# A change to a kernel

A Trainium2 kernel in raw Bass. Each change is traced through the code before it is run; then its result is given, and at the end why.

## The inputs

From the reference program:

~~~python
D_MODEL = 1024
BATCH = 1
SEQ = 256
DEPTH = 1
GRID_W = 64
CTX_LEN = 256
N_BRANCH = 3
D_BR = D_MODEL // 2
HY_ORDER = 2
HY_BANDS = 16
HY_POS_DIM = 1 + 2 * HY_BANDS
HY_FILTER_HID = 64
HY_DECAY_SLOW = 3.07
HY_DECAY_FAST = 15.35
FN_GROUPS = 4
FN_GROUP_W = D_BR // FN_GROUPS
ML_HEADS = 4
ML_HD = D_BR // ML_HEADS
ML_CHUNK = 128
ML_FGATE_LO = 3.0
ML_FGATE_HI = 6.0
P_HY = 3 * D_BR
P_FN = D_BR
P_ML = 4 * D_BR
P_MLG = 4 * ML_HEADS
P_GATE = N_BRANCH * D_MODEL
OFF_FN = P_HY
OFF_ML = OFF_FN + P_FN
OFF_MLG = OFF_ML + P_ML
OFF_GATE = OFF_MLG + P_MLG
P_TOT = OFF_GATE + P_GATE
MOE_GROUPS = 4
MOE_PER_GROUP = 4
MOE_EXPERTS = MOE_GROUPS * MOE_PER_GROUP
MOE_TOPK = 2
EXPERT_HID = D_MODEL // 4
EPS = 1e-6
DEPTH_2 = 2
HEAD_DIM = 64
D_MIX = D_MODEL
A_HEADS = (3 * D_MIX) // (8 * HEAD_DIM)
A_WIDTH = A_HEADS * HEAD_DIM
IDX_HEADS = 4
IDX_DIM = HEAD_DIM
DSA_TOPK_MAX = 256
B_HEADS = D_MIX // (4 * HEAD_DIM)
B_QK_DIM = HEAD_DIM // 2
B_WIDTH = B_HEADS * HEAD_DIM
def setup_inputs(seed=0):
    out = dict(first_inputs(seed))
    for name, value in second_inputs(seed + 1).items():
        if name != "x":
            out[name + "_2"] = value
    return out
def setup_inputs(seed=0):
    import zlib
    import numpy as np
    out = dict(_drawn_inputs(seed))
    spreads = {}
    factors = {'norm1_w': 3.059,
     'norm2_w': 5.322,
     'hy_f_freq': 3.845,
     'ml_conv_b': 8.0,
     'ml_norm_w': 5.69,
     'moe_rg_b': 8.0,
     'moe_re_b': 8.0,
     'diff_lambda_2': 3.7,
     'diff_subln_2': 8.0,
     'g_attn_2': 6.464,
     'g_ffn_2': 5.451,
     'g_final_2': 5.578}
    for name, (base, spread) in spreads.items():
        noise = np.random.default_rng([zlib.crc32(name.encode()), seed]).standard_normal(out[name].shape)
        drawn = base * np.exp(spread * noise) if base else spread * noise
        out[name] = __import__('jax').numpy.asarray(drawn.astype(out[name].dtype))
    for name, factor in factors.items():
        out[name] = (out[name] * factor).astype(out[name].dtype)
    return out
~~~

## The kernel

This version passes the check below. Parts that the changes do not touch are left out, as marked.

~~~python
import math
from contextlib import ExitStack
import concourse.bass as bass
import numpy as np
from concourse import mybir
F32 = mybir.dt.float32
I32 = mybir.dt.int32
ALU = mybir.AluOpType
ACT = mybir.ActivationFunctionType
AX = mybir.AxisListType
P = 128
T = 256
NT = T // P
D = 1024
KD = D // P
DBR = D // 2
NBR = DBR // P
NH = 4
# ... lines 19 to 26 left out
E2 = 8
A_H, B_H, C_H, HD = 6, 4, 6, 64
# ... lines 29 to 39 left out
CONST = {}
# ... lines 41 to 44 left out
    CONST[_n] = (_at, _w)
    _at += _w
NTABLE = _at
NCONST = NTABLE
NEARLY, NFILTER = CONST["cs"][0], CONST["ict"][0]
# ... lines 50 to 91 left out
def shape_constants():
    blob = np.zeros((P, NTABLE), np.float32)
# ... lines 94 to 116 left out
    sel = np.zeros((P, NH, P))
    for h in range(NH):
        sel[h, h] = sel[32 + h, h] = -1.0
# ... lines 120 to 141 left out
NROW = 2 * NA - 4
# ... lines 143 to 168 left out
CAP, NB = 96, 3
MOE_WIDTHS = {"moe1": (4 * E1H,), "moe2": (1024, 1024, 768)}
MOE_JOBS = {"moe1": G1, "moe2": E2}
# ... lines 172 to 230 left out
PLAN = unit_plan()
# ... lines 232 to 247 left out
R_PJ, R_FM, R_SM, R_PT, R_IX, R_SEL, R_ROT = 0, 5512, 10376, 12424, 13448, 13960, 14480
R_SG, R_AT = 0, 512
R_AS, R_AR = 6144, 12288
R_MG, R_MA, R_MT, R_YA, R_HE, R_SE, R_ST, R_YE, R_IOTA, R_MW, R_YB, R_ROW = 0, 2048, 4096, 6144, 8192, 9728, 9920, 10944, 11968, 12096, 12288, 14400
# ... lines 252 to 258 left out
JOBS = [(br, h0, n, qb) for br, h0, n in (("B", 0, 4), ("B", 4, 4), ("A", 0, 4), ("A", 4, 2), ("C", 0, 4), ("C", 4, 2))
# ... lines 260 to 269 left out
def build(nc, A, blob_in, out):
    with ExitStack() as ctx:
        def sb(name, shape, dt=F32):
            return ctx.enter_context(nc.sbuf_tensor(name, shape, dt))
        sems = {}
        def sem(name):
            if name not in sems:
                sems[name] = ctx.enter_context(nc.semaphore(name))
            return sems[name]
        ring = sb("ring", [P, NS, SLOT])
        blob = sb("blob", [P, NCONST])
        colv = sb("colv", [P, NCOL])
        x = sb("x", [P, NT, D])
        xn = sb("xn", [P, NT * D])
        hT = sb("hT", [P, KD, T])
        late = sb("late", [P, 2 * D])
        grow = sb("grow", [P, 2, D])
# ... lines 287 to 292 left out
        rw = sb("rw", [P, KD, 32])
# ... lines 294 to 300 left out
        gac = sb("gac", [P, 8])
        kn = sb("kn", [P, 8])
        st = sb("st", [P, 16])
        comb = sb("comb", [P, NT, E1 + 4])
# ... lines 305 to 310 stand in the diff
        en = sb("en", [P, 16])
        dn = sb("dn", [P, 16])
        posi = sb("posi", [P, NT], I32)
        posf = sb("posf", [P, NT])
# ... lines 315 to 320 left out
        ps = ctx.enter_context(nc.psum_tensor("ps", [P, 8, 512], F32))
        def const(name, n=P):
            o, w = CONST[name]
            return blob[0:n, o:o + w]
# ... lines 325 to 336 left out
        ident = const("ident")
# ... lines 338 to 342 left out
        wmlg = grow[:, 1, 768:1024].rearrange("p (k n) -> p k n", k=KD)
# ... lines 344 to 356 left out
        xn2 = xn[:, :].rearrange("p (b n) -> p b n", b=NT)
# ... lines 358 to 360 left out
        quad_full = [sem(f"quad{s}_full") for s in range(4)]
        quads = ring[:, :, :].rearrange("p s n -> p (s n)").rearrange("p (s n) -> p s n", s=4)
        cell_full = [sem(f"cell{c}_full") for c in range(NCELL)]
        cells = ring[:, :, :].rearrange("p s n -> p (s n)").rearrange("p (c n) -> p c n", c=NCELL)
# ... lines 365 to 371 stand in the diff
        one_head = [rowv[:, :].rearrange("p (h n) -> p h n", h=4), late[:, 0:D].rearrange("p (h n) -> p h n", h=4)]
        def pq(b, o, ri):
            at_ = R_PQ[b, o] + ri * DBR
            return arena[:, at_:at_ + DBR]
        def sq(b, o, ri):
            at_ = R_SQ + o * 2048 + b * 1024 + ri * DBR
# ... lines 378 to 383 stand in the diff
            def enter(entry):
                s, free, _ = entry
                if free:
                    sp.wait_ge(used, free)
                return s
            def columns(s, src, width, of=ring, ready=full):
                dst = of[:, s, 0:KD * width].rearrange("p (k n) -> p k n", k=KD)
                for a, b in ((0, 3), (3, 6), (6, 8)):
                    sp.dma_start(dst[:, a:b, :], src[a * P:b * P, :].rearrange("(k p) n -> p k n", p=P)).then_inc(ready[s], 16)
            def chunk(s, wg, wu, wd):
                for i, w in enumerate((wg, wu)):
# ... lines 395 to 398 left out
            def straight(name, j):
# ... lines 400 to 403 left out
                if name == "ada0":
                    columns(s, A["ada_w"][0, :, h], 512, quads, quad_full)
                elif name == "ada1":
                    columns(s, A["w_ada_2"][0, :, h], 512, quads, quad_full)
                elif name == "ada2":
                    columns(s, A["w_ada_2"][1, :, h], 512)
                elif name == "in1":
                    columns(s, A["w_in"][0, :, IN1_COLS[j]:IN1_COLS[j] + 512], 512, quads, quad_full)
                elif name == "out1":
                    columns(s, A["w_out"][0, :, h], 512)
                elif name.startswith("in2"):
                    o, w = IN2_COLS[j]
                    columns(s, A["w_in_2"][int(name[-1]), :, o:o + w], w)
                elif name.startswith("out2"):
                    columns(s, A["w_out_2"][int(name[-1]), :, h], 512)
                elif name == "ff":
                    chunk(s, A["w_ff_gate_2"][0, :, c], A["w_ff_up_2"][0, :, c], A["w_ff_down_2"][0, c, :])
                else:
                    gate_and_branch(s, j)
            def gate_and_branch(s, j):
                k, half = MERGE_ORDER[j // 2], j % 2
                src = A["w_in"][0, :, GATE0 + (2 * k + half) * 512:GATE0 + (2 * k + half + 1) * 512]
                dst = ring[:, s, 0:4096].rearrange("p (k n) -> p k n", k=KD)
                for a in (0, 4):
                    sp.dma_start(dst[:, a:a + 4, :],
                                 src[a * P:(a + 4) * P, :].rearrange("(k p) n -> p k n", p=P)).then_inc(full[s], 16)
                sp.dma_start(ring[:, s, 4096:SLOT].rearrange("p (k n) -> p k n", k=NBR),
                             A["w_branch"][0, k, :, half * 512:(half + 1) * 512].rearrange("(k p) n -> p k n", p=P)
# ... lines 432 to 435 left out
            g1, u1, d1 = A["moe_w_gate"][0], A["moe_w_up"][0], A["moe_w_down"][0]
            g2, u2, d2 = A["w_exp_gate_2"][0], A["w_exp_up_2"][0], A["w_exp_down_2"][0]
            def gate_up_cell(name, step, k):
# ... lines 439 to 442 left out
                for i, (w1, w2) in enumerate(((g1, g2), (u1, u2))):
                    dst = cells[:, cell, i * width:(i + 1) * width]
                    if name == "moe1":
                        sp.dma_start(dst.rearrange("p (e n) -> p e n", e=4),
                                     w1[4 * job:4 * job + 4, rows, :].rearrange("e p n -> p e n")).then_inc(cell_full[cell], 16)
                    else:
                        sp.dma_start(dst, w2[job, rows, base:base + width]).then_inc(cell_full[cell], 16)
            def down_cell(name, step, m):
# ... lines 451 to 453 left out
                dst = cells[:, cell, :].rearrange("p (r n) -> p r n", r=2)
                base = 1024 * c
                for r in range(2):
                    if name == "moe1":
# ... lines 458 to 460 left out
                    sp.dma_start(dst[:, r, :], src).then_inc(cell_full[cell], 16)
# ... lines 462 to 470 left out
            moe_cells("moe1")
# ... lines 472 to 475 left out
            moe_cells("moe2")
            for b in range(NT):
                sp.wait_ge(sem("y_final"), b + 1)
                sp.dma_start(out[0, b * P:(b + 1) * P, :], xn2[:, b, :]).then_inc(sem("stored"), 16)
            sp.wait_ge(sem("stored"), 16 * NT)
        @block.gpsimd
        def _(pool):
# ... lines 483 to 490 stand in the diff
            pool.dma_start(rb1[:, 4:20], A["moe_re_b"][0].partition_broadcast(P)).then_inc(sem("rows_in"), 16)
            pool.dma_start(rw[:, :, 0:4], A["moe_rg_w"][0].rearrange("(k p) n -> p k n", p=P)).then_inc(sem("rows_in"), 16)
            pool.dma_start(rw[:, :, 4:20], A["moe_re_w"][0].rearrange("(k p) n -> p k n", p=P)).then_inc(sem("rows_in"), 16)
            pool.dma_start(subln[:, :, :].rearrange("p a b -> p (a b)"),
                           A["diff_subln_2"].rearrange("a b -> (a b)").partition_broadcast(P)).then_inc(sem("rows_in"), 16)
# ... lines 496 to 507 stand in the diff
                with pool.If(over > 0):
# ... lines 509 to 514 stand in the diff
                            dst = region((R_YA, R_YB)[t_], NT, D)[:, b, :]
                            pool.indirect_dma_start(dst, None, rows_of[name][:, :],
                                                    bass.IndirectOffsetOnAxis(ap=rowi[:, 2 * t_ + b:2 * t_ + b + 1], axis=0)
                                                    ).then_inc(sem(f"{name}_rows"), 16)
                pool.drain()
        @block.tensor
        def _(pe):
            mm = nc.tensor.matmul
            def busy(n, bank, at=0):
                for _ in range(n):
                    mm(ps[:, bank, at:at + T], const("ones"), blob[:, 0:T], start=True, stop=True)
# ... lines 526 to 537 left out
            def ada_columns(g):
                pe.wait_ge(sem("strip_in"), STRIPS_1 + g + 1)
                rows = region(R_AR, 512)
                for m in range(4):
                    last = mm(ps[:, 2, 16 * g + m:16 * g + m + 13:4], rows[:, m * P:(m + 1) * P], ident[:, 0:P:32],
# ... lines 543 to 565 left out
            def strip_columns(i):
# ... lines 567 to 580 left out
                for m in range(4):
                    if i == LAST_STRIP:
                        dst = ps[:, 3, o + m:o + m + 4 * NROW - 3:4]
                    else:
                        dst = ps[:, 3, o + n * m:o + n * m + n]
# ... lines 586 to 680 left out
            def norm_of_filters():
# ... lines 682 to 684 left out
                for o in range(2):
                    for g, (b, ri) in enumerate((b, ri) for b in range(NT) for ri in range(2)):
# ... lines 687 to 693 left out
            def spectrum(i):
# ... lines 695 to 699 left out
                    pe.wait_ge(sem("spectra_tables_in"), 16)
                for m in range(NT):
                    for b in range(NT):
                        last = mm(ps[:, 6 + m, :], const2(("cs", "ss")[ri])[:, b, m * P:(m + 1) * P], pq(b, o, ri),
# ... lines 704 to 710 stand in the diff
                            k = 2 * g + r
                            last = mm(ps[32 * g:32 * g + 32, 4, i * T:(i + 1) * T], wmlg[:, k, :], src[:, k, :],
                                      start=r == 0, stop=r == 1)
# ... lines 714 to 720 stand in the diff
            def gate_columns():
                pe.wait_ge(sem("ml_ready"), 3)
                for sbk in range(4):
                    nc.tensor.transpose(ps[:, 5, sbk * 64:(sbk + 1) * 64], gi[:, sbk * P:(sbk + 1) * P], ident[0:64, 0:64])
                for b in range(NT):
                    last = nc.tensor.transpose(ps[:, 4, b * 64:(b + 1) * 64], gf[:, T + b * P:T + (b + 1) * P], ident[0:64, 0:64])
# ... lines 727 to 756 left out
            def ml_turn():
                pe.wait_ge(sem("ml_ready"), 4)
                for c in range(NH):
                    for b in range(NT):
                        last = nc.tensor.transpose(ps[:, 6 + c // 2, (c % 2) * T + b * P:(c % 2) * T + (b + 1) * P],
                                                   vt[:, b, c * P:(c + 1) * P], ident)
# ... lines 763 to 969 left out
            def moe_mm(name, i):
                steps, jobs, (gu, dn) = moe_steps(name), MOE_JOBS[name], PLAN[name]
                final = len(MOE_WIDTHS[name]) - 1
                sel, selT, ye = region(R_SE, NT, CAP), region(R_ST, T)[0:CAP], region(R_YE, D)[0:CAP]
                he, actT, actT8 = region(R_HE, 2, KD, CAP), region(R_MT, 2, 4, T), region(R_MT, 8, T)
                per_e = 4 if name == "moe1" else 1
                pe.wait_ge(sem("masks"), i + 1)
                for b in range(NT):
                    for s_ in range(b + 1):
                        last = mm(ps[:, 3, 128 + b * 16:128 + b * 16 + jobs], const2("upto")[:, s_, b * P:(b + 1) * P],
                                  msk[:, s_, 0:jobs], start=s_ == 0, stop=s_ == b)
# ... lines 981 to 994 left out
                def down(m, entry, rows, blocks, bank, opens, closes, count):
                    cell = entry[0]
                    pe.wait_ge(cell_full[cell], count)
                    for r in range(2):
                        o = (2 * m + r) * 32
                        for t_ in range(blocks):
                            for q in range(4):
                                last = mm(ps[32 * q:32 * q + 32, bank + t_ // 2, (t_ % 2) * 256:(t_ % 2 + 1) * 256],
                                          rows[:, t_, o:o + 32], cells[:, cell, r * D + q * 256:r * D + (q + 1) * 256],
                                          start=opens and r == 0 and t_ % 2 == 0,
                                          stop=closes and r == 1 and (t_ % 2 == 1 or t_ == blocks - 1))
# ... lines 1006 to 1015 stand in the diff
                    if name == "moe1" and j == 0:
                        pe.wait_ge(sem("weighted"), 1)
                    for t_ in range(NB if name == "moe1" else 0):
                        for q in range(4):
                            o = T + per_e * t_
                            for b in range(NT):
                                last = mm(ps[32 * q:32 * q + 32, x0 + 2, o:o + per_e], sel[:, b, 32 * t_:32 * t_ + 32],
                                          comb[:, b, per_e * j:per_e * (j + 1)], start=b == 0, stop=b == NT - 1)
                    last.then_inc(sem(f"{name}_gathered"), 1)
# ... lines 1025 to 1028 left out
                def small():
                    gather(0, 3)
                    gathered = 1
                    for s in range(len(steps) + 1):
                        a0, x0 = 3 * (s % 2), 3 * ((s + 1) % 2)
                        if s == 0:
                            busy(3, a0)
                        elif s == len(steps) and name == "moe1":
                            busy(5, a0)
                        pe.wait_ge(sem(f"{name}_he"), 2 * gathered)
                        job, c, width = steps[s] if s < len(steps) else (jobs, 0, 0)
                        if s < len(steps):
                            for k in range(KD):
                                e = gu[s][k]
                                gate_up(k, e, width // 4, NB, he[:, job % 2], a0, DMA2 * e[2])
                                if k == 5 and c == final and job + 1 < jobs:
                                    if s:
                                        pe.wait_ge(sem(f"{name}_actT"), NB * s)
                                    gather(job + 1, x0)
# ... lines 1048 to 1059 left out
                    pe.wait_ge(sem(f"{name}_ye"), 2 * jobs)
                    for p in range(4):
                        spread(p)
                    if name == "moe1":
                        busy(26, 4)
                def large_weights():
                    pe.wait_ge(sem("weighted"), i + 1)
                    for t_ in range(8):
                        for q in range(4):
                            n = per_e * jobs
                            last = mm(ps[32 * q:32 * q + 32, 0, t_ * n:(t_ + 1) * n],
                                      ident[:, 32 * (t_ % 4):32 * (t_ % 4) + 32], comb[:, t_ // 4, 0:n], start=True, stop=True)
# ... lines 1072 to 1129 left out
            for l in range(2):
# ... lines 1131 to 1289 left out
                def turn_rows(ks, bank):
                    for i, k in enumerate(ks):
                        for b in range(NT):
                            last = nc.tensor.transpose(ps[:, bank, i * T + b * P:i * T + (b + 1) * P], xn2[:, b, k * P:(k + 1) * P], ident)
# ... lines 1294 to 1321 left out
                        pe.wait_ge(sem("yT_late"), l + 1)
                out_proj(f"out2_{l}", hT, rows_turned)
                turn(f"f{l}", fill=(0, 6))
                if l == 0:
# ... lines 1326 to 1332 stand in the diff
            moe_mm("moe2", 1)
        @block.scalar
        def _(act):
            ac = nc.scalar.activation
            def sqrt_of(i, width, src, dst):
                act.wait_ge(sem("ms"), i)
                ac(dst, src, ACT.Sqrt).then_inc(sem("std"), 1)
            def row_std(src, b, at, scale=1.0):
                ac(region(R_MA, D), src[:, b, :], ACT.Square, scale=scale, accum_out=st[:, at + b:at + b + 1])
                act.drain()
                ac(st[:, at + 2 + b:at + 3 + b], st[:, at + b:at + b + 1], ACT.Sqrt, scale=1.0 / D, bias=const("eps")
                   ).then_inc(sem("row_std"), 1)
            def block_stds(c, again=False):
                ac(warm[:, :], const("ones")[:, 0:1], ACT.Sqrt)
                for b in range(NT):
                    act.wait_ge(sem("block_in"), NT * c + b + 1)
                    row_std(x, b, 0)
                    if again:
                        act.wait_ge(sem("row_scaled"), b + 1)
                        row_std(xn2, b, 8, st[:, 4 + b:5 + b])
            act.dma_start(colv[:, :], A["columns"][:, :]).then_inc(sem("cols_in"), 16)
            act.dma_start(blob[:, 0:NEARLY], blob_in[:, 0:NEARLY]).then_inc(sem("ident_in"), 16)
            act.dma_start(h_flat[0:64, 0:NFILT], A["filter"][:, :]).then_inc(sem("filter_in"), 16)
            act.dma_start(x[:, :, :], A["x"][0].rearrange("(b p) d -> p b d", p=P)).then_inc(sem("x_in"), 16)
            act.dma_start(fw3, A["hy_f_w3"][0]).then_inc(sem("w3_in"), 16)
            act.dma_start(late[:, :].rearrange("p (b d) -> p b d", b=NT),
                          A["ctx"][0].rearrange("(b p) d -> p b d", p=P)).then_inc(sem("ctx_in"), 16)
            act.dma_start(blob[:, NEARLY:NFILTER], blob_in[:, NEARLY:NFILTER]).then_inc(sem("spectra_tables_in"), 16)
            def turned(n, dst, gain, shift, bank=4):
                act.wait_ge(sem("turned"), 2 * n)
                for k in range(KD // 2, KD):
                    last = ac(dst[:, k, :], ps[:, bank + k // 2, (k % 2) * T:(k % 2 + 1) * T], ACT.Identity,
# ... lines 1365 to 1375 left out
            for i, name in enumerate(("c", "c_ctx", "c_2")):
# ... lines 1377 to 1397 left out
            def z_in(name, half):
                p = PASSES.index(name)
                act.wait_ge(*half_done(sem, p, half))
                dst, b0 = targets[name]
# ... lines 1402 to 1492 left out
            def moe_silu(name, i):
# ... lines 1494 to 1499 left out
                def he_in(j, x0):
                    act.wait_ge(sem(f"{name}_gathered"), j + 1)
                    for k in range(KD // 2, KD):
                        last = ac(he[:, j % 2, k, :], ps[:, x0 + k // 4, (k % 4) * CAP:(k % 4 + 1) * CAP], ACT.Identity,
                                  bias=mod[:, 24 + k:25 + k], scale=ga[:, 8 + k:9 + k])
                    last.then_inc(sem(f"{name}_he"), 1)
                def small():
                    he_in(0, 3)
                    for s in range(len(steps) + 1):
                        a0, x0 = 3 * (s % 2), 3 * ((s + 1) % 2)
                        if s < len(steps):
                            job, c, width = steps[s]
                            if c == final and job + 1 < jobs:
                                he_in(job + 1, x0)
# ... lines 1514 to 1518 left out
                        if s and steps[s - 1][1] == final:
# ... lines 1520 to 1527 left out
                            if j < jobs - 1:
                                act.wait_ge(sem(f"{name}_ye"), 2 * (j + 1))
                                act.dma_start(rows_of[name][j * CAP:(j + 1) * CAP, :], ye[0:CAP, :]).then_inc(sem(f"{name}_stored"), 16)
# ... lines 1531 to 1536 left out
                def large_rows(rounds, s):
                    act.wait_ge(used, rounds * units + dn[s][-1][3])
                    for t_ in range(8):
                        for q in range(4):
                            last = ac(xn2[32 * (t_ % 4):32 * (t_ % 4) + 32, t_ // 4, q * 256:(q + 1) * 256],
                                      ps[32 * q:32 * q + 32, t_ // 2, (t_ % 2) * 256:(t_ % 2 + 1) * 256], ACT.Copy)
                    last.then_inc(sem(f"{name}_ye"), 1)
                def large():
                    large_silu(0, 0)
                    n = len(MOE_WIDTHS[name])
                    with act.Fori(0, jobs - 1) as j:
# ... lines 1548 to 1550 left out
                    r = (jobs - 1) * n
# ... lines 1552 to 1556 left out
                    large()
                with act.Else():
                    small()
                act.drain()
# ... lines 1561 to 1567 stand in the diff
            act.wait_ge(sem("rt_max"), 1)
            for b in range(NT):
                ac(rt[:, b, 24:28], rt[:, b, 0:4], ACT.Exp, bias=rt[:, b, 28:29], accum_out=rt[:, b, 29:30])
            ac(rt[:, :, 31:32], rt[:, :, 30:31], ACT.Exp).then_inc(sem("rt_exp"), 1)
            moe_silu("moe1", 0)
            block_stds(1, again=True)
            for l in range(2):
# ... lines 1575 to 1597 left out
                def probs_in(j):
# ... lines 1599 to 1601 left out
                    dst, src_ = pt[:, 0:heads * 2 * P], all_ps[:, 3072:3072 + heads * 2 * P]
                    if qb == 0:
                        dst, src_ = (t.rearrange("p (h s n) -> p h s n", s=2, n=P)[:, :, 0, :] for t in (dst, src_))
                    ac(dst, src_, ACT.Copy).then_inc(sem("pt_in"), 1)
# ... lines 1606 to 1655 left out
                def rows_in(n, ks, bank):
# ... lines 1657 to 1679 left out
        def _(dve):
            v = nc.vector
            fence = dve.drain
            def bc(ap, *shape):
                return ap.to_broadcast(list(shape))
# ... lines 1685 to 1716 left out
            def rstd(i, src):
# ... lines 1718 to 1720 left out
                v.tensor_scalar(st[:, 0:2], st[:, 0:2], 1.0 / D, EPS, ALU.mult, ALU.add).then_inc(sem("ms"), 1)
# ... lines 1722 to 1724 left out
            def norm_rows(i, src):
                rstd(i, src)
                for b in range(NT):
                    v.tensor_scalar(xn2[:, b, :], src[:, b, :], st[:, 4 + b:5 + b], None, ALU.mult).then_inc(sem("normed"), 1)
# ... lines 1729 to 1736 left out
            def block_rows(count, b):
# ... lines 1738 to 1740 left out
                v.tensor_scalar(xn2[:, b, :], x[:, b, :], st[:, 4 + b:5 + b], None, ALU.mult).then_inc(sem("normed"), 1)
# ... lines 1742 to 1752 left out
            v.tensor_scalar(st[:, 0:2], st[:, 0:2], 1.0 / D, EPS, ALU.mult, ALU.add).then_inc(sem("ms"), 1)
# ... lines 1754 to 1757 left out
            for b in range(NT):
                v.tensor_scalar(xn2[:, b, :], x[:, b, :], st[:, 4 + b:5 + b], None, ALU.mult).then_inc(sem("normed"), 1)
# ... lines 1760 to 1856 left out
            dve.wait_ge(sem("rows_in"), 16 * N_ROWS_IN)
# ... lines 1858 to 1882 left out
            def scans(dst, src, op, second):
                for d, segments in ((0, (slice(0, 2 * T),)), (1, (slice(0, T), slice(T, 2 * T)))):
                    r = slice(32 * d, 32 * d + 32)
                    for i, seg in enumerate(segments):
                        if i:
                            fence()
                        views = [a[r, seg] if d == 0 else a[r, seg][:, ::-1] for a in (dst, src, second)]
                        v.tensor_tensor_scan(*views, dst[r, 0:1] if i else 0.0, op, op)
# ... lines 1891 to 1894 left out
            scans(gm, gi, ALU.max, gi)
            v.tensor_tensor(gf, gB, gm, ALU.add).then_inc(sem("ml_ready"), 1)
            o_in(1)
            dve.wait_ge(sem("ml_cols_mm"), 1)
# ... lines 1899 to 1905 stand in the diff
                h, d = divmod(j, 2)
                w = xn[:, (j % 2) * 1024:(j % 2 + 1) * 1024].rearrange("p (s n) -> p s n", s=4)
                dve.wait_ge(sem("ml_m"), j + 1)
                if j >= 2:
# ... lines 1910 to 2035 left out
            for g in range(16):
                c = 16 + g if g < 8 else 32 + g
                last = v.tensor_scalar(xn[:, g * P:(g + 1) * P], ident, mod[:, c:c + 1], None, ALU.mult)
            last.then_inc(sem("diag"), 1)
            merge(6)
            merge(7)
# ... lines 2042 to 2048 stand in the diff
                                           ALU.mult, ALU.add, lamt[:, 2 * l + i:2 * l + i + 1])
                    fence()
            v.tensor_copy(posf[:, :], posi[:, :]).then_inc(sem("lam_in"), 1)
            fence()
# ... lines 2053 to 2068 left out
            def gate_rows(a):
                for g in range(16):
                    c = 16 + g if g < 8 else 32 + g
                    last = v.tensor_scalar(xn[:, g * P:(g + 1) * P], ident, mod[:, c:c + 1], None, ALU.mult)
# ... lines 2073 to 2076 left out
            def add_gated(b, a, n, src, row):
                v.tensor_tensor(xn2[:, b, a:a + n], src, grow[:, row, a:a + n], ALU.mult)
                fence()
                return v.tensor_tensor(x[:, b, a:a + n], x[:, b, a:a + n], xn2[:, b, a:a + n], ALU.add)
            def out_add(stage, i, count):
                dve.wait_ge(sem("first_rows_mm"), i)
                add_gated(0, 0, D, all_ps[:, 0:D], 0).then_inc(sem("block_in"), 1)
# ... lines 2084 to 2091 left out
            def first_of(dst, val, m, n):
                v.tensor_tensor(both(64, n), both(val, n), bc(both(m, 1), P, NT, n), ALU.is_equal)
# ... lines 2094 to 2097 left out
                v.scalar_tensor_tensor(both(dst, n), both(72, n), 1.0, both(64, n), ALU.is_equal, ALU.mult)
# ... lines 2099 to 2150 left out
            def router2():
                dve.wait_ge(sem("router_mm"), 4)
                v.tensor_copy(both(0, E2), ps[:, 3, T:T + 64].rearrange("p (b n) -> p b n", b=NT)[:, :, 0:E2])
                fence()
                top2(0, E2)
                v.tensor_tensor(msk[:, :, :], both(48, E2), both(56, E2), ALU.add).then_inc(sem("masks"), 1)
                v.tensor_tensor(both(30, 1), both(33, 1), both(32, 1), ALU.subtract).then_inc(sem("rt_max"), 1)
            def weights2():
                dve.wait_ge(sem("rt_exp"), 2)
                top2_weights(E2, None, comb[:, :, 0:E2])
                v.memset(dn[:, 12:13], 0.0).then_inc(sem("weighted"), 1)
            ya = region(R_YA, NT, D)
# ... lines 2163 to 2167 left out
            def moe_act(name, i, between):
                steps, jobs, down_ = moe_steps(name), MOE_JOBS[name], PLAN[name][1]
# ... lines 2170 to 2173 left out
                count = ps[:, 3, 128:160].rearrange("p (b n) -> p b n", b=NT)[:, :, 0:jobs]
                v.tensor_reduce(rt[:, 0, 64:65], count[:, NT - 1, :], AX.X, ALU.max)
                v.tensor_tensor(slots[:, :, 0:jobs], count, msk[:, :, 0:jobs], ALU.mult)
                fence()
                v.tensor_scalar(flags[:, i:i + 1], rt[:, 0, 64:65], float(CAP), None, ALU.is_gt).then_inc(sem("flag"), 1)
                sel, selT, ye = region(R_SE, NT, CAP), region(R_ST, T)[0:CAP], region(R_YE, D)
                yb = region(R_YB, NT, D)
                pos, rowx, roww = region(R_ROW, NT, E2), region(R_ROW + 16, 4), region(R_ROW + 20, 4)
                he, sg, act_ = region(R_HE, 2, KD, CAP), region(R_MG, 8, T), region(R_MA, 8, T)
                actT, actT8 = region(R_MT, 2, 4, T), region(R_MT, 8, T)
                per_e = 4 if name == "moe1" else 1
                w_, w_all = region(R_MW, 2, NB * per_e), region(R_MW + 24, 8, per_e * jobs)
                def select(j):
                    for b in range(NT):
                        last = v.tensor_scalar(sel[:, b, :], iota[:, 0:CAP], slots[:, b, j:j + 1], None, ALU.is_equal)
# ... lines 2189 to 2193 left out
                def he_in(j, x0):
                    dve.wait_ge(sem(f"{name}_gathered"), j + 1)
                    for k in range(KD // 2):
                        v.tensor_scalar(he[:, j % 2, k, :], ps[:, x0 + k // 4, (k % 4) * CAP:(k % 4 + 1) * CAP],
                                        ga[:, 8 + k:9 + k], mod[:, 24 + k:25 + k], ALU.mult, ALU.add)
                    if name == "moe1":
                        v.tensor_copy(w_[:, j % 2, :], ps[:, x0 + 2, T:T + NB * per_e])
                    if j == jobs - 1:
                        v.tensor_copy(selT, ps[0:CAP, x0 + 2, 0:T])
                    fence()
                    v.memset(dn[:, 4:5], 0.0).then_inc(sem(f"{name}_he"), 1)
                    if j + 1 < jobs:
                        select(j + 1)
                    fence()
                def index():
                    if name == "moe1":
                        hot = [msk[:, :, 0:jobs]]
                    else:
# ... lines 2212 to 2219 stand in the diff
                            v.tensor_tensor_reduce(w_all[:, 1, 0:jobs - 1], h[:, b, 0:jobs - 1], pos[:, b, 0:jobs - 1], 1.0, 0.0,
                                                   ALU.mult, ALU.add, rowx[:, 2 * t_ + b:2 * t_ + b + 1])
                            v.tensor_scalar(roww[:, 2 * t_ + b:2 * t_ + b + 1], h[:, b, jobs - 1:jobs], -1.0, 1.0, ALU.mult, ALU.add)
                            fence()
                            if name == "moe2":
                                v.tensor_tensor(roww[:, 2 * t_ + b:2 * t_ + b + 1], roww[:, 2 * t_ + b:2 * t_ + b + 1],
                                                rt[:, b, 35 + t_:36 + t_], ALU.mult)
                    n = NT * len(hot)
                    v.tensor_copy(rowi[:, 0:n], rowx[:, 0:n]).then_inc(sem(f"{name}_index"), 1)
                    fence()
                def small():
                    he_in(0, 3)
                    index()
                    for s in range(len(steps) + 1):
                        a0, x0 = 3 * (s % 2), 3 * ((s + 1) % 2)
                        if s < len(steps):
                            job, c, width = steps[s]
                            n = width // 4
                            if c == final and job + 1 < jobs:
                                he_in(job + 1, x0)
                            for t_ in range(NB):
                                dve.wait_ge(sem(f"{name}_silu"), NB * s + t_ + 1)
                                if name == "moe2":
                                    last = v.tensor_tensor(act_[:, t_, 0:n], sg[:, t_, 0:n], ps[:, a0 + t_, n:2 * n], ALU.mult)
                                for e in range(per_e if name == "moe1" else 0):
# ... lines 2245 to 2259 left out
                        if name == "moe2" and s == len(steps) - 2:
                            rows_in()
                    if name == "moe1":
                        dve.wait_ge(sem(f"{name}_rows"), 16 * NT * picked[name])
                    for b in range(NT):
                        dve.wait_ge(sem(f"{name}_spread"), 2 * b + 2)
                        rest = all_ps[:, b * D:(b + 1) * D]
                        if name == "moe1":
                            v.scalar_tensor_tensor(xn2[:, b, :], ya[:, b, :], roww[:, b:b + 1], rest, ALU.mult, ALU.add)
                            fence()
                            last = add_gated(b, 0, D, xn2[:, b, :], 1)
                        else:
                            v.scalar_tensor_tensor(xn2[:, b, :], rest, comb[:, b, jobs - 1:jobs], grow[:, 1, :], ALU.mult, ALU.mult)
                            fence()
                            last = v.tensor_tensor(x[:, b, :], x[:, b, :], xn2[:, b, :], ALU.add)
                        last.then_inc(sem("block_in"), 1)
                        between(b)
                def rows_in():
                    dve.wait_ge(sem(f"{name}_rows"), 16 * NT * picked[name])
# ... lines 2279 to 2305 left out
                def large():
                    v.memset(ya, 0.0)
                    dve.wait_ge(sem(f"{name}_sel"), 2)
                    v.tensor_copy(w_all, ps[:, 0, 0:8 * per_e * jobs].rearrange("p (t n) -> p t n", t=8)).then_inc(sem(f"{name}_sel"), 1)
# ... lines 2310 to 2325 left out
                    for b in range(NT):
                        add_gated(b, 0, D, ya[:, b, :], 1).then_inc(sem("block_in"), 1)
# ... lines 2328 to 2344 left out
            def last_rows(b):
# ... lines 2346 to 2348 left out
                v.tensor_scalar(xn2[:, b, :], xn2[:, b, :], st[:, 4 + b:5 + b], None, ALU.mult).then_inc(sem("y_final"), 1)
# ... lines 2350 to 2356 left out
            for b in range(NT):
# ... lines 2358 to 2362 left out
                v.tensor_scalar(xn2[:, b, :], x[:, b, :], st[:, 12 + b:13 + b], None, ALU.mult).then_inc(sem("normed"), 1)
            for l in range(2):
# ... lines 2365 to 2384 left out
                sel = region(R_SEL, 2, T)
# ... lines 2386 to 2459 left out
                def outputs_in(j):
# ... lines 2461 to 2467 left out
                    dst = xn2[:, qb, c:c + heads * HD].rearrange("p (h n) -> p h n", n=HD)
# ... lines 2469 to 2555 left out
                if l == 0:
# ... lines 2557 to 2565 left out
                    add_gated(0, 0, D, all_ps[:, 2048:2048 + D], 1).then_inc(sem("block_in"), 1)
                    dve.wait_ge(used, USED["ff"][NCH - 1])
                    add_gated(1, 0, D, all_ps[:, 2048 + D:4096], 1).then_inc(sem("block_in"), 1)
# ... lines 2569 to 2598 left out
~~~

## The check

Each version is built for the chip and then run in the instruction-level simulator with its race detector on. The run must end, and the outputs must be finite and agree with the reference within bounds. A version can fail by a data race, a semaphore race, a deadlock, NaN or inf, wrong values, a read of memory that it has not written, or a refusal by the build. The simulator fills memory that was never written with NaN and refuses most reads of bytes that still belong to an earlier tile.

## Change 1, to the kernel above

~~~diff
--- before.py
+++ after.py
@@ -305,6 +305,7 @@
         msk = sb("msk", [P, NT, E2])
         slots = sb("slots", [P, NT, E2 + 1])
         rowi = sb("rowi", [P, 4], I32)
+        rowj = sb("rowj", [P, 4], I32)
         flags = sb("flags", [P, 2], I32)
         rt = sb("rt", [P, NT, 96])
         gcol = sb("gcol", [P, 32])
@@ -365,7 +366,7 @@
         DMA2 = 32
         used = sem("units_used")
         DMA3 = 48
-        N_ROWS_IN = 8
+        N_ROWS_IN = 10
         scores_of = region(R_ST, T)
         def sm_of(j):
             return region(SM_AT[SM_CELL[j]], 4, T)
@@ -378,6 +379,9 @@
             return arena[:, at_:at_ + DBR]
         rows_of = {name: nc.dram_tensor(f"rows_{name}", ((MOE_JOBS[name] - 1) * CAP, D), F32).ap() for name in MOE_JOBS}
         picked = {"moe1": 1, "moe2": 2}
+        sorted_of = {name: nc.dram_tensor(f"sorted_{name}", (MOE_JOBS[name] * CAP, D), F32).ap() for name in MOE_JOBS}
+        n_filled = {name: -(-MOE_JOBS[name] * CAP // T) for name in MOE_JOBS}
+        fetch = [blob[0:CAP, CONST[name][0]:CONST[name][0] + D] for name in ("cs", "ict")]
         block = ctx.enter_context(nc.Block())
         @block.sync
         def _(sp):
@@ -483,8 +487,8 @@
             pool.dma_start(region(R_DEC, 2048), A["hy_decay"][0].rearrange("o d c -> (o d c)").partition_broadcast(P)
                            ).then_inc(sem("decay_in"), 16)
             pool.wait_ge(sem("half_mm"), 2)
-            pool.dma_start(blob[:, NFILTER:NCONST], blob_in[:, NFILTER:NCONST]).then_inc(sem("consts_in"), 16)
-            pool.dma_start(wmlg[:, :, :].rearrange("p k n -> p (k n)"), A["gate_columns"][:, :]).then_inc(sem("wmlg_in"), 16)
+            pool.dma_start(blob[:, NFILTER:NCONST], blob_in[:, NFILTER:NCONST]).then_inc(sem("rows_in"), 16)
+            pool.dma_start(wmlg[:, :, :].rearrange("p k n -> p (k n)"), A["gate_columns"][:, :]).then_inc(sem("rows_in"), 16)
             pool.dma_start(rowv[:, :], A["b_in"][0, ML0 + 2 * DBR:MLG0].partition_broadcast(P)).then_inc(sem("rows_in"), 16)
             pool.dma_start(mlnw[:, :], A["ml_norm_w"][0].partition_broadcast(P)).then_inc(sem("rows_in"), 16)
             pool.dma_start(rb1[:, 0:4], A["moe_rg_b"][0].partition_broadcast(P)).then_inc(sem("rows_in"), 16)
@@ -496,12 +500,16 @@
             pool.dma_start(posi[:, :], A["positions_2"][0].rearrange("(b p) -> p b", p=P), allow_slow_non_contiguous=True).then_inc(sem("rows_in"), 16)
             pool.wait_ge(sem("hy_u"), 3)
             pool.dma_start(lamr[:, :, :, :].rearrange("p a b c -> p (a b c)"),
-                           A["diff_lambda_2"].rearrange("a b c -> (a b c)").partition_broadcast(P)).then_inc(sem("lamr_in"), 16)
+                           A["diff_lambda_2"].rearrange("a b c -> (a b c)").partition_broadcast(P)).then_inc(sem("rows_in"), 16)
+            for name in ("moe1", "moe2"):
+                for r0 in range(0, MOE_JOBS[name] * CAP, T):
+                    r1 = min(r0 + T, MOE_JOBS[name] * CAP)
+                    pool.dma_start(sorted_of[name][r0:r1, :], A["x"][0, 0:r1 - r0, :]).then_inc(sem(f"{name}_sorted"), 16)
             pool.wait_ge(sem("turned"), 6)
             pool.dma_start(late[:, 0:D], A["norm_f_w"].partition_broadcast(P)).then_inc(sem("late_in"), 16)
             pool.dma_start(late[:, D:2 * D], A["g_final_2"].partition_broadcast(P)).then_inc(sem("late_in"), 16)
             pool.wait_ge(sem("router_mm"), 1)
-            pool.dma_start(rw[:, :, 0:E2], A["w_router_2"][0].rearrange("(k p) n -> p k n", p=P)).then_inc(sem("rw2_in"), 16)
+            pool.dma_start(rw[:, :, 0:E2], A["w_router_2"][0].rearrange("(k p) n -> p k n", p=P)).then_inc(sem("rows_in"), 16)
             for i, name in enumerate(("moe1", "moe2")):
                 pool.wait_ge(sem("flag"), i + 1)
                 over = pool.value_load(flags[P - 1:P, i:i + 1], min_val=0, max_val=1)
@@ -509,6 +517,17 @@
                     pool.drain()
                 with pool.Else():
                     pool.wait_ge(sem(f"{name}_index"), 1)
+                    pool.wait_ge(sem(f"{name}_sorted"), 16 * n_filled[name])
+                    for t_ in range(picked[name]):
+                        for b in range(NT):
+                            pool.indirect_dma_start(sorted_of[name][:, :],
+                                                    bass.IndirectOffsetOnAxis(ap=rowj[:, 2 * t_ + b:2 * t_ + b + 1], axis=0),
+                                                    xn2[:, b, :], None).then_inc(sem(f"{name}_sorted"), 16)
+                    pool.wait_ge(sem(f"{name}_sorted"), 16 * (n_filled[name] + NT * picked[name]))
+                    for j in range(1, MOE_JOBS[name]):
+                        if j >= 2:
+                            pool.wait_ge(sem(f"{name}_gathered"), j - 1)
+                        pool.dma_start(fetch[j % 2], sorted_of[name][j * CAP:(j + 1) * CAP, :]).then_inc(sem(f"{name}_fetched"), 16)
                     pool.wait_ge(sem(f"{name}_stored"), 16 * (MOE_JOBS[name] - 1))
                     for t_ in range(picked[name]):
                         for b in range(NT):
@@ -704,7 +723,7 @@
                                   start=b == 0, stop=b == NT - 1)
                 last.then_inc(sem("spectra_mm"), 1)
             def gate_rows_in():
-                pe.wait_ge(sem("wmlg_in"), 16)
+                pe.wait_ge(sem("rows_in"), 16 * N_ROWS_IN)
                 for i, src in enumerate((hTc, hT)):
                     for r in range(2):
                         for g in range(4):
@@ -714,7 +733,7 @@
                 last.then_inc(sem("gate_rows_mm"), 1)
             def gates_apart():
                 pe.wait_ge(sem("ml_ready"), 2)
-                pe.wait_ge(sem("consts_in"), 16)
+                pe.wait_ge(sem("rows_in"), 16 * N_ROWS_IN)
                 for i in range(2):
                     last = mm(ps[0:64, 4 + i, :], const("gsel")[:, 64 * i:64 * i + 64], gate_in, start=True, stop=True)
                 last.then_inc(sem("gates_mm"), 1)
@@ -1006,10 +1025,14 @@
                     last.then_inc(used, 1)
                 def gather(j, x0):
                     pe.wait_ge(sem(f"{name}_sel"), j + 1)
+                    if j:
+                        pe.wait_ge(sem(f"{name}_fetched"), 16 * j)
                     for k in range(KD):
-                        for b in range(NT):
-                            last = mm(ps[:, x0 + k // 4, (k % 4) * CAP:(k % 4 + 1) * CAP], xn2[:, b, k * P:(k + 1) * P], sel[:, b, :],
-                               start=b == 0, stop=b == NT - 1)
+                        dst = ps[:, x0 + k // 4, (k % 4) * CAP:(k % 4 + 1) * CAP]
+                        if j:
+                            last = nc.tensor.transpose(dst, fetch[j % 2][:, k * P:(k + 1) * P], ident[0:CAP, 0:CAP])
+                        for b in range(NT if j == 0 else 0):
+                            last = mm(dst, xn2[:, b, k * P:(k + 1) * P], sel[:, b, :], start=b == 0, stop=b == NT - 1)
                     if j == jobs - 1:
                         for b in range(NT):
                             last = nc.tensor.transpose(ps[0:CAP, x0 + 2, b * P:(b + 1) * P], sel[:, b, :], ident)
@@ -1326,7 +1349,7 @@
                     for c, entry in enumerate(PLAN["ff"][0]):
                         s = unit(entry)
                         chunk_mm(s, 2 * c + 2, c == 0, c == NCH - 1, group=ADA_GROUP.get(c))
-            pe.wait_ge(sem("rw2_in"), 16)
+            pe.wait_ge(sem("rows_in"), 16 * (N_ROWS_IN + 2))
             busy(2, 0)
             router("f1", 1)
             busy(6, 0)
@@ -1561,7 +1584,7 @@
             def router_in(i):
                 act.wait_ge(sem("router_mm"), 2 * i + 1)
                 ac(scores_of, ps[:, 3, 0:T], ACT.Copy).then_inc(sem("router_rows"), 1)
-            act.wait_ge(sem("consts_in"), 16)
+            act.wait_ge(sem("rows_in"), 16 * N_ROWS_IN)
             block_stds(0)
             turned(3, hT, ga[:, 8:16], mod[:, 24:32])
             router_in(0)
@@ -1899,7 +1922,7 @@
             v.tensor_copy(gcol[:, :].rearrange("p (s d h) -> p s d h", s=4, d=2),
                           ps[:, 5, 0:256].rearrange("p (s d x) -> p s d x", s=4, d=2)[:, :, :, 0:NH]).then_inc(sem("ml_cols"), 1)
             dve.wait_ge(sem("ml_cols"), 2)
-            dve.wait_ge(sem("consts_in"), 16)
+            dve.wait_ge(sem("rows_in"), 16 * N_ROWS_IN)
             fence()
             hh = region(R_VT, NT, NH, P)
             def weight_args(j):
@@ -2042,7 +2065,7 @@
             dve.wait_ge(sem("gaterow_mm"), 1)
             v.tensor_copy(grow[:, :, :].rearrange("p a n -> p (a n)"), all_ps[:, 2048:4096]).then_inc(sem("gaterow_in"), 1)
             merge(8)
-            dve.wait_ge(sem("lamr_in"), 16)
+            dve.wait_ge(sem("rows_in"), 16 * (N_ROWS_IN + 1))
             for l in range(2):
                 for i in range(2):
                     v.tensor_tensor_reduce(lamj, lamr[:, l, 2 * i, :], lamr[:, l, 2 * i + 1, :], 1.0, 0.0,
@@ -2212,8 +2235,15 @@
                         hot = [rt[:, :, 48:48 + jobs], rt[:, :, 56:56 + jobs]]
                     v.tensor_scalar(w_all[:, 0, 0:jobs], iota[:, 0:jobs], float(CAP), -float(CAP) - 1.0, ALU.mult, ALU.add)
                     fence()
-                    v.tensor_tensor(pos[:, :, 0:jobs - 1], slots[:, :, 0:jobs - 1],
-                                    bc(w_all[:, 0, 0:jobs - 1].unsqueeze(1), P, NT, jobs - 1), ALU.add)
+                    v.tensor_tensor(pos[:, :, 0:jobs], slots[:, :, 0:jobs],
+                                    bc(w_all[:, 0, 0:jobs].unsqueeze(1), P, NT, jobs), ALU.add)
+                    fence()
+                    for t_, h in enumerate(hot):
+                        for b in range(NT):
+                            v.tensor_tensor_reduce(w_all[:, 1, 0:jobs], h[:, b, 0:jobs], pos[:, b, 0:jobs], 1.0, 0.0,
+                                                   ALU.mult, ALU.add, rowx[:, 2 * t_ + b:2 * t_ + b + 1])
+                            fence()
+                    v.tensor_copy(rowj[:, 0:NT * len(hot)], rowx[:, 0:NT * len(hot)])
                     fence()
                     for t_, h in enumerate(hot):
                         for b in range(NT):
~~~

### Trace

1. The hunks, in order.
- A new SBUF tile `rowj` [P,4] I32, 16 bytes per partition.
- `N_ROWS_IN` goes from 8 to 10.
- New DRAM tensors `sorted_moe1`, `sorted_moe2`; `n_filled`; `fetch`, two [96,1024] views of `blob` at "cs" and "ict".
- The `consts_in` and `wmlg_in` increments become `rows_in`.
- The `lamr_in` and `rw2_in` increments become `rows_in`; fill DMAs are added on `{name}_sorted`.
- The Pool small path gains scatters of `xn2` into `sorted_of` and fetches into `fetch[j % 2]` on `{name}_fetched`.
- PE waits: `gate_rows_in` and `gates_apart` now wait for 160 of `rows_in`.
- PE `gather`: for j≥1, transposes of the fetched rows replace the selection matmuls.
- PE waits for 192 before `router("f1", 1)`; ACT and DVE wait for 160; DVE waits for 176 before the lambdas.
- DVE `index` computes positions for all jobs and fills `rowj`.

2. Count of `rows_in`. After `half_mm` the Pool issues consts, wmlg, rowv, mlnw, two rb1, two rw, subln and posi. That is 10, or 160. No wait stands between these, so moving PE's wait to 160 creates no cycle. lamr makes 176 and rw2 makes 192; the constants agree.

3. Can a wait for 160 be met by lamr's increments? lamr is issued after `pool.wait_ge(sem("hy_u"), 3)`, which is not a wait on `rows_in`. If some engine passed 160 before the third `hy_u`, the count already stands and nothing is ambiguous. The lines that raise `hy_u` are left out, so this remains open. For 176 against rw2: rw2 waits for `router_mm` 1, while DVE waits for 176 after `merge(8)`, ahead of the `out_add` body that raises `block_in`. ACT's `block_stds(0)` needs `block_in` before the router's input exists, so rw2 follows the 176 wait. The 192 wait has no later increment to confuse it.

4. Fills. moe1 has G1 jobs; `D_BR`-independent grouping gives 4, so 384 rows in pieces of 256 and 128, and `n_filled` = 2. moe2 has 8 jobs, 768 rows, three pieces, `n_filled` = 3. Sources `A["x"][0, 0:256]` and `[0, 0:128]` are in bounds. Pool waits for 32 or 48 before scattering, which are full totals with nothing else in flight on that semaphore. Unoccupied rows hold finite input values instead of zeros. For moe1 the gathered `comb` weight of an empty slot is zero; picked rows come by index and the last job spreads through `selT`, so an empty slot reaches no token.

5. Indices. `slots` is the inclusive count, hence 1-based, and is compared to `iota`, so `iota` is taken as 1-based. `w_all[:, 0, j]` = (j+1)*96-97 = 96j-1, and adding slot s gives 96j+s-1: row 0 for the first token of job 0, 767 for slot 96 of job 7. `pos` is E2 = 8 wide, so 8 jobs fit. Each reduce is followed by `fence()`, `rowj` is copied before the second loop rewrites `rowx`, and a fence precedes the increment of `{name}_index`. Pool waits for that index, so `rowj` is written and visible.

6. Scatter. The argument order is out, out offset, in, in offset: `sorted_of`, the offset, `xn2[:, b, :]`, None, which mirrors the gather. Destination rows within one DMA are unique, since each token has its own slot; the two top-2 choices have different jobs. Is the source overwritten early? In moe1 DVE writes `xn2` only after `{name}_rows`, and Pool issues those gathers after the full `sorted` wait of 16*(2+2)=64, or 16*(3+4)=112. That closes moe1; moe2's `rows_in` body is partly hidden but begins with the same wait.

7. Where `fetch` lies. `const2("cs")` and "ss" are 2×256 each, and "cs" starts at `NEARLY`, so 1024 columns from it could be cs plus ss. What follows "ict" is in left-out lines, so whether `upto` or another live constant is covered cannot be shown.

8. Transposes. Input [96,128], identity [96,96], output [128,96] fp32; (k%4)*96+96 is at most 384 columns of a 512-column bank. The operands and shape are legal. Every k region is complete in one instruction, so no accumulation is broken.

9. Reuse of the two fetch buffers. j=1 goes to `fetch[1]` at once. j=2 waits for `gathered` 1 and goes to `fetch[0]`. j=3 waits for `gathered` 2, so gather(1) has read `fetch[1]`. j=7 waits for 6, after gather(5). Write-after-read is ordered. There is no cycle either: gather(j) needs fetch j, which of the gathers needs only earlier ones.

10. Does PE's wait identify its own fetch? All fetches do `.then_inc(sem(f"{name}_fetched"), 16)`, and PE does `pe.wait_ge(sem(f"{name}_fetched"), 16 * j)`. Run moe1: `index()` runs in DVE after `he_in(0, 3)`, which waited for `gathered` 1. So when Pool passes `{name}_index`, `gathered` is already 1. Fetch 1 is issued, and the j=2 wait for `gathered` 1 passes at once, so fetch 2 is issued with fetch 1 still in flight. Nothing in between waits for `fetched` 16.

11. PE at gather(1) waits for 16. Each DMA posts its 16 as separate increments from engines that finish independently. The Trainium skill's DMA page states that two DMAs in flight on one semaphore let a wait for the first pass on the second's early completions, and asks for one semaphore per in-flight slot. For example, 12 from fetch 1 and 4 from fetch 2 meet 16 while part of `fetch[1]` is stale. Sharing the Pool queue does not order completion.

12. Middle and last trips. Fetch 3 may be issued once gather(1) is done, while PE's gather(2) wait for 32 is pending and fetch 2 may be unfinished. In moe2, fetch 7 likewise overlaps the wait for 96 of gather(6). Only the last wait (48 or 112) is a full total. The ambiguity recurs for every earlier job.

13. Other places. Pool waits for `{name}_stored` at its total. `rowj` adds 16 bytes. Four semaphore names disappear and four appear, so the number is level. The concurrent scatters touch disjoint rows; how a detector treats data-dependent DRAM ranges is not shown.

14. Ranking. The fetch semaphore is ambiguous from moe1's first fetched job, by the code's own order. The possible `rows_in`/lamr ambiguity comes earlier in the run but depends on hidden lines, and it would be of the same kind. The consequence on data would be a read of `fetch[1]` unordered with its DMA, but the broken wait is the primary fault. A semaphore race is expected.

Verdict before the run: it fails with a semaphore race (chance of passing: 14 in 100).

### Result

The version failed with a semaphore race.

~~~text
SemaphoreRace: PE (I-3009) waits for semaphore $131 moe1_fetched >= 16, which can be met by Pool (I-1414) (incremented it to 16) and also by Pool (I-1416) (incremented it to 32): on hardware the wait may pass after either.
~~~

## Trying a fix

Steps 10 and 11: PE I-3009 is gather(1)'s wait for moe1_fetched >= 16; Pool I-1414 is fetch 1, I-1416 fetch 2. Each later fetch must follow the earlier one's full count. The `lamr` increment gets the same order after the 160 of `rows_in`, left open in step 3.

~~~diff
--- before.py
+++ after.py
@@ -500,4 +500,5 @@
             pool.dma_start(posi[:, :], A["positions_2"][0].rearrange("(b p) -> p b", p=P), allow_slow_non_contiguous=True).then_inc(sem("rows_in"), 16)
             pool.wait_ge(sem("hy_u"), 3)
+            pool.wait_ge(sem("rows_in"), 16 * N_ROWS_IN)
             pool.dma_start(lamr[:, :, :, :].rearrange("p a b c -> p (a b c)"),
                            A["diff_lambda_2"].rearrange("a b c -> (a b c)").partition_broadcast(P)).then_inc(sem("rows_in"), 16)
@@ -528,4 +529,5 @@
                         if j >= 2:
                             pool.wait_ge(sem(f"{name}_gathered"), j - 1)
+                            pool.wait_ge(sem(f"{name}_fetched"), 16 * (j - 1))
                         pool.dma_start(fetch[j % 2], sorted_of[name][j * CAP:(j + 1) * CAP, :]).then_inc(sem(f"{name}_fetched"), 16)
                     pool.wait_ge(sem(f"{name}_stored"), 16 * (MOE_JOBS[name] - 1))
~~~

Fetch j now starts only after 16 * (j - 1), so its increments follow all that PE's earlier waits counted. Fetch 1 needs nothing from PE and each later one only gather(j - 2), so no cycle arises. No semaphore or memory is added. Waiting for 160 before `lamr` needs only DMAs already issued. The remaining risk is the extent of `fetch` over left-out constants, and values later in the run that the race hid. Chance of passing: 77 in 100.

The patched version passed the check.

The pass confirms the two waits together; nothing was run on a chip. The fetch wait cures the race but gives up overlapping fetches. "must follow the earlier one's full count" is too strong: a semaphore per buffer would also do, as would issuing each fetch after PE's wait for the earlier one. "Fetch 1 needs nothing from PE" is false: `index()` follows `he_in(0, 3)`, which waits for gather(0). There is still no cycle, because gather(0) waits for no fetch. The `lamr` wait, not tested alone, guards a case resting on left-out lines, so it may be unneeded order.

## Why change 1 failed

The deciding rule is on the Trainium skill's DMA page: only a DMA's full count means that its data has landed, and two DMAs in flight on one semaphore can meet the first one's wait early. From j = 2 on, `gathered` puts fetch j after gather(j - 2) and so orders the reuse of its buffer, but it leaves fetch j unordered with fetch j - 1 and with PE's wait for that fetch. Before the change `gather` read `xn2` through selection matmuls, so no fetch existed. A chip would be exposed too: PE could transpose stale parts of `fetch[1]`. That harm is not run.

The trace in hindsight. The verdict before the first run was right, and steps 10 and 11 decided it. The recounts hold: 10 DMAs make 160, then 176 and 192; the scatter totals are 64 and 112; the fetch totals are 48 and 112.

Step 3 left open whether lamr's increment could meet the wait for 160. The patched version orders that increment after the 160, so its pass does not show whether the earlier lines were at fault. It keeps the `fetch` views of step 7 and the scatters of step 13, and the check finds no fault in either. Step 4's four jobs and step 7's sizes rested on left-out lines; step 5 assumed a 1-based `iota`.

To carry over. When a change sends successive DMAs through alternating buffers on one semaphore and a wait counts only some of them, check that every increment it does not count is ordered after the increments it counts or after the wait itself. Another way is to give each buffer its own semaphore and to reuse the buffer only after the consumer's wait and its reads of the buffer. A wait that the consumer has freed one buffer does not by itself order the DMA in flight into the other.
